# A change to a kernel

A Trainium2 kernel in Tile. Each change is traced through the code before it is run; then its result is given, and at the end why.

## The inputs

From the reference program:

~~~python
D_MODEL = 1024
BATCH = 1
SEQ = 1024
DEPTH = 1
D_MIX = D_MODEL
HG_HEADS = 4
HG_DK = 128
HG_DV = 128
HG_WIDTH = HG_HEADS * HG_DV
HG_CHUNK = 64
SG_GROUPS = 4
SG_CH = 128
SG_WIDTH = SG_GROUPS * SG_CH
SG_CHUNK = 128
IN_COLS = 3 * HG_HEADS * HG_DK + HG_WIDTH + 2 * SG_WIDTH
SPLIT_POINTS = (HG_HEADS * HG_DK, 2 * HG_HEADS * HG_DK, 2 * HG_HEADS * HG_DK + HG_WIDTH,
                2 * HG_HEADS * HG_DK + 2 * HG_WIDTH)
MOE_GROUPS = 4
MOE_EXPERTS_PER_GROUP = 8
MOE_EXPERTS = MOE_GROUPS * MOE_EXPERTS_PER_GROUP
MOE_TOP_K = 2
MOE_HIDDEN = 512
MOE_BLOCK = 128
ALPHA = (2.0 * DEPTH) ** 0.25
BETA = (8.0 * DEPTH) ** -0.25
LN_EPS = 1e-5
RMS_EPS = 1e-6
kernel_name = "hymba_hgrn2_gmlp_hiermoe_deepnorm_adaln"
_first_inputs = setup_inputs
_narrow_inputs = setup_inputs
~~~

The reference program's inputs, by name, type and shape:

~~~text
x: float32 [1, 1024, 1024]
c: float32 [1, 1024]
w_ada: float32 [1, 1024, 6144]
b_ada: float32 [1, 6144]
w_in: float32 [1, 1024, 3072]
lb_logits: float32 [2, 512]
hg_norm_w: float32 [1, 128]
sg_ln_g: float32 [1, 512]
sg_ln_b: float32 [1, 512]
sg_w: float32 [1, 4, 128, 128]
sg_b: float32 [1, 4, 128]
w_out: float32 [1, 1024, 1024]
ln1_g: float32 [1, 1024]
ln1_b: float32 [1, 1024]
router_group_w: float32 [1, 1024, 4]
router_group_b: float32 [1, 4]
router_expert_w: float32 [1, 4, 1024, 8]
router_expert_b: float32 [1, 4, 8]
w_up: float32 [1, 32, 1024, 1024]
w_down: float32 [1, 32, 512, 1024]
ln2_g: float32 [1, 1024]
ln2_b: float32 [1, 1024]
~~~

## The kernel

This version passes the check below. Parts that the changes do not touch are left out, as marked.

~~~python
from collections import deque
from contextlib import ExitStack
import concourse.bass as bass
import concourse.tile as tile
from concourse import mybir
from concourse.bass import ds
from concourse._compat import with_exitstack
F32 = mybir.dt.float32
F32R = mybir.dt.float32r
BF16 = mybir.dt.bfloat16
I32 = mybir.dt.int32
U32 = mybir.dt.uint32
U8 = mybir.dt.uint8
AF = mybir.ActivationFunctionType
OP = mybir.AluOpType
AX = mybir.AxisListType
PSUM = bass.MemoryType.PSUM
ALPHA = 2.0 ** 0.25
LN_EPS = 1e-5
RMS_EPS = 1e-6
P = 128
T = 1024
D = 1024
# ... lines 24 to 55 stand in the diff
MX = (2, 0, 0, 2)
MG = 1
M0 = 2
G1 = 5
G2 = 7
W8 = 0
WM = 0
# ... lines 63 to 73 left out
COLS = [slice(0, 512), slice(512, 1024)]
@with_exitstack
def tile_hybrid_moe_layer(
    ctx: ExitStack, tc: tile.TileContext,
    x: bass.AP, c: bass.AP, w_ada: bass.AP, b_ada: bass.AP, w_in: bass.AP, lb_logits: bass.AP,
    hg_norm_w: bass.AP, sg_ln_g: bass.AP, sg_ln_b: bass.AP, sg_w: bass.AP, sg_b: bass.AP,
    w_out: bass.AP, ln1_g: bass.AP, ln1_b: bass.AP, rg_w: bass.AP, rg_b: bass.AP,
    re_w: bass.AP, re_b: bass.AP, w_up: bass.AP, w_down: bass.AP, ln2_g: bass.AP, ln2_b: bass.AP,
    out: bass.AP,
):
    nc = tc.nc
    V, S, G, PE = nc.vector, nc.scalar, nc.gpsimd, nc.tensor
    dram = ctx.enter_context(tc.tile_pool(name="dram", bufs=1, space=bass.MemoryType.DRAM))
# ... lines 87 to 96 left out
    ps = start.enter_context(tc.tile_pool(name="ps0", bufs=1, space=PSUM, reuse_waits="tile"))
    ctx.enter_context(tc.manual_schedule())
    pools = [(ps, 2)]
# ... lines 100 to 107 left out
    def row_bcast(ap, n):
        return bass.AP(tensor=ap.tensor, offset=ap.offset, ap=[[0, P], [1, n]])
    def load(dst, src):
        nc.sync.dma_start(dst, src)
    QP, Fg, TL, Vv_ = (p1.tile([P, 2048], F32, name=n) for n in ("QP", "Fg", "TL", "Vv"))
    vec = [p1.tile([P, 1024], F32, name=f"vec{i}") for i in range(5)]
    wct, sgc = (wsg[:, sl].rearrange("p (h t) -> p h t", h=NH) for sl in (slice(0, 512), slice(512, 1024)))
    g2p = cst([P, 1024], F32, "g2p")
# ... lines 116 to 118 left out
    h2d = dram.tile([T, D], F32, name="h2d")
    xad = dram.tile([T + P, D], F32, name="xad")
    wd = dram.tile([2 * T, 1], F32, name="wd")
# ... lines 122 to 138 left out
    wraw = [p2.tile([P, 2, 512], F32, name=f"wr{k}") for k in range(3)]
# ... lines 140 to 157 left out
    def w_split(u):
        if u < len(units):
            hi, lo, w = (t[:, :, 256 * (u in LATE):] for t in (whi[u % 2], wlo[u % 2], wraw[u % 3]))
            S.activation(hi, w, AF.Copy)
            (G if u % 3 == 2 and u > W8 else V).tensor_tensor(lo, w, hi, op=OP.subtract)
# ... lines 163 to 167 left out
    def xw_split(k):
        w = x_raw(k // 2)[:, k % 2]
        S.activation(xhi[:, k % 2], w, AF.Copy)
        G.tensor_tensor(xlo[:, k % 2], w, xhi[:, k % 2], op=OP.subtract)
    def w_split_row(k):
        u, j = divmod(k, 2)
        hi, lo, w = (t[:, j] for t in (whi[u % 2], wlo[u % 2], wraw[u % 3]))
        S.activation(hi, w, AF.Copy)
        (V if k in WV else G).tensor_tensor(lo, w, hi, op=OP.subtract)
# ... lines 177 to 190 left out
    G.iota(jp, pattern=[[1, P]], base=0, channel_multiplier=-1)
    ident = cst([P, P], F32, "ident")
    V.tensor_scalar(ident, jp, 0.0, None, op0=OP.is_equal)
    ones = cst([P, P], F32, "ones")
    V.memset(ones, 1.0)
    ptr = sm((P, 24))
    PE.transpose(ptr, small, ident[0:24, 0:24])
# ... lines 198 to 200 left out
    S.activation(cact, sv[:, 0:8], AF.Silu)
# ... lines 202 to 208 left out
    def ada1_sum(j, ks):
        w, ac = ada1_tile(j), ada1_acc(j)
        for k in ks:
# ... lines 212 to 216 left out
        if ks[-1] == 7 and MG:
            V.tensor_tensor(ac[:, 0], ac[:, 0], ac[:, 1], op=OP.add)
    def ada1_turn(j):
        p, ac = sm((P, 2)), ada1_acc(j)
        for a in range(2):
            for k in range(2 - MG):
                PE.matmul(p[:, a:a + 1], ac[:, k, a * P:(a + 1) * P], ones[:, 0:1], start=k == 0, stop=k == 1 - MG)
        return p
    def h_turn(half, k):
        p = sm()
        for i in range(4):
            PE.transpose(p[:, i * P:(i + 1) * P], x_tile(half, k)[:, i], ident)
        return p
    htmp = [vec[4][:, sl] for sl in COLS]
    def h_hi(k, p, between=lambda: None):
        S.activation(hTh[k], p, AF.Identity, bias=sh1[:, k:k + 1], scale=sc1[:, k:k + 1])
        between()
        S.activation(htmp[k % 2], p, AF.Identity, bias=sh1[:, k:k + 1], scale=sc1[:, k:k + 1])
    def h_lo(k):
        V.tensor_tensor(hTl[k], htmp[k % 2], hTh[k], op=OP.subtract)
# ... lines 237 to 249 left out
    def tl(lv, pair):
        if lv == 0:
            t, o, n = Fg, 0, 2048
        elif lv < 7:
# ... lines 254 to 257 left out
    def diag(c4):
# ... lines 259 to 261 left out
        V.tensor_tensor(Ab[c4], p, ident[:, None, :].to_broadcast([P, 4, P]), op=OP.mult)
        if c4 % 2:
            sl = slice((c4 // 2) * 1024, (c4 // 2 + 1) * 1024)
            V.tensor_tensor(QP[:, sl], QP[:, sl], Fg[:, sl], op=OP.mult)
    def level(lv, c4):
# ... lines 267 to 269 left out
        for hd in range(4):
            PE.matmul(p[:, hd], chd(KS)[:, c4, hd],
                      chd(QP)[:, c4, hd].rearrange("p (b two i) -> p b two i", two=2, i=h)[:, :, 1, :],
                      start=True, stop=True)
        V.copy_predicated(Ab[c4].rearrange("p d (b two i) -> p d b two i", two=2, i=h)[:, :, :, 1, :],
                          masks[lv].rearrange("p (b i) -> p b i", i=h)[:, None].to_broadcast([P, 4, nb, h]), p)
        if c4 % 2:
            pr = c4 // 2
            sl = slice(pr * 1024, (pr + 1) * 1024)
            tv = tl(lv, pr).rearrange("p (b two) -> p b two", two=2)
            n2 = 512 >> lv
            qv = QP[:, sl].rearrange("p (b two i) -> p b two i", two=2, i=h)[:, :, 1, :]
            kv = KS[:, sl].rearrange("p (b two i) -> p b two i", two=2, i=h)[:, :, 0, :]
# ... lines 283 to 285 left out
    def hgrn_items():
        items = [lambda c4=c4: diag(c4) for c4 in range(4)]
        for lv in range(7):
            items += [lambda lv=lv, c4=c4: level(lv, c4) for c4 in range(4)]
        return items
# ... lines 291 to 294 left out
    def out_items(half):
        def turn_k(c4):
            pk = sm((P, 4, P))
            for hd in range(4):
                PE.transpose(pk[:, hd], chd(KS)[:, c4, hd], ident)
            S.activation(KT, pk, AF.Copy)
        def mix(c4):
# ... lines 302 to 308 left out
            S.activation(ya, p, AF.Copy)
            S.activation(sq, p, AF.Square)
            V.tensor_reduce(r, sq, axis=AX.X, op=OP.add)
# ... lines 312 to 325 left out
        def scale(c4):
# ... lines 327 to 330 left out
        def turn_y(c4):
            pt = sm((P, 4, P))
            for hd in range(4):
                PE.transpose(pt[:, hd], ya[:, hd], ident)
            S.activation(yA[half][:, :, c4 * P:(c4 + 1) * P], pt, AF.Copy)
        last = half == 1
        items = []
        for c4 in range(5):
            if c4:
                items.append(lambda c4=c4: scale(c4 - 1))
            if c4 < 4 and not (last and c4 == 3):
                items.append(lambda c4=c4: turn_k(c4))
            else:
                items.append(lambda: None)
# ... lines 345 to 356 left out
    def gmlp_norms():
        def stats():
            for i in range(4):
                V.bn_aggr(vmv[:, i], vst[:, i])
            sd = vmv[:, :, 1]
            V.tensor_scalar(sd, sd, LN_EPS, None, op0=OP.add)
            S.activation(sd, sd, AF.Sqrt)
        def norm():
            sd = vmv[:, :, 1]
# ... lines 366 to 384 left out
    def ada2_step(i):
        k, j = divmod(i, 4)
        w = halves(y1a)[i % 2]
        if i < 4:
            S.activation(av[j], w, AF.Copy, scale=cact[:, k:k + 1])
        elif j:
            S.activation(w, w, AF.Copy, scale=cact[:, k:k + 1])
# ... lines 392 to 403 left out
    def ada2_items():
        st = {}
        def bc(j):
            r = []
            for sl in COLS:
                p = sm()
                PE.matmul(p, ones, av[j][:, sl], start=True, stop=True)
                r.append((p, sl))
# ... lines 412 to 415 left out
        def b():
            for p, sl in bc(0):
                S.activation(g1p[:, sl], p, AF.Identity, bias=1.0)
# ... lines 419 to 423 left out
        def d():
# ... lines 425 to 427 left out
            S.activation(vag, vag, AF.Copy, scale=ALPHA)
            S.activation(vab, vab, AF.Copy, scale=ALPHA)
        return [a, b, lambda: None, c_, d]
    before = cst([P, P], BF16, "before")
# ... lines 432 to 442 left out
    def const_small():
        ptr = sm((P, 16))
        PE.transpose(ptr, small2, ident[0:16, 0:16])
        V.tensor_copy(sv[:, 24:40], ptr)
    def const_lb():
        l0, l1 = sv[:, 24:28], sv[:, 28:32]
        V.tensor_tensor(lm, l0, l1, op=OP.max)
        V.tensor_tensor(le[:, 0], l0, lm, op=OP.subtract)
        V.tensor_tensor(le[:, 1], l1, lm, op=OP.subtract)
# ... lines 452 to 456 left out
    def const_iotas():
        si = uu_[:, 256:320].bitcast(I32)
        G.iota(si, pattern=[[0, 64]], base=0, channel_multiplier=1)
        for lv in range(7):
            h = 1 << lv
            ti = uu_[:, 320 + 64 * lv:384 + 64 * lv].bitcast(I32)
            G.iota(ti, pattern=[[2 * h, 64 // h], [1, h]], base=h, channel_multiplier=0)
        imp = dict(allow_small_or_imprecise_dtypes=True)
        G.iota(iota, pattern=[[1, 256]], base=0, channel_multiplier=0, **imp)
        G.iota(pv, pattern=[[1, 1]], base=0, channel_multiplier=1, **imp)
        G.iota(aid1, pattern=[[256, 8], [1, 2]], base=1, channel_multiplier=2, **imp)
        G.iota(thr, pattern=[[128, 7]], base=128, channel_multiplier=0, **imp)
        G.iota(gcol, pattern=[[1, 4], [0, 8]], base=0, channel_multiplier=0, **imp)
# ... lines 470 to 483 left out
    def const_router():
        V.tensor_scalar(sent, pv, 2.0, 2.0 * T + 1.0, op0=OP.mult, op1=OP.add)
        V.tensor_scalar(before, jp, 0.0, None, op0=OP.is_gt)
# ... lines 487 to 496 left out
    def const_gmlp():
        upto = uu_[:, 128:256]
        V.tensor_scalar(upto, jp, 0.0, None, op0=OP.is_ge)
        pw = sm((P, NH, P))
        for g in range(NH):
            PE.transpose(pw[:, g], sgraw[:, g, :], ident)
        V.tensor_tensor(wct, pw, upto[:, None, :].to_broadcast([P, NH, P]), op=OP.mult)
    def const_gmlp2():
        pr = sm((P, NH, P))
        PE.matmul(pr, ones, wct, start=True, stop=True)
# ... lines 507 to 515 left out
    def warm():
        for _ in range(WM):
            PE.matmul(ax[1], ones, x_tile(0, 0).rearrange("p i n -> p (i n)"), start=True, stop=True)
    def first_mm(k, part=range(6)):
        u, j = divmod(k, 2)
        for i in part:
            p, hi, lo = (a[i], whi[u % 2], wlo[u % 2]) if i < 4 else (ax[i - 4], xhi, xlo)
            sl = slice(i % 4 * P, (i % 4 + 1) * P)
# ... lines 524 to 528 left out
    def unit_mm(u, a, after, part=range(4)):
        half, b, kc = units[u]
        hi, lo = whi[u % 2], wlo[u % 2]
        for i in part:
            sl = slice(i * P, (i + 1) * P)
# ... lines 534 to 545 left out
    def evac(half, b, i, p):
        pc = p.rearrange("p (c t) -> p c t", c=4)
        if b == 0:
            S.activation(chd(QP)[:, :, i], pc, AF.Silu)
        elif b == 1:
# ... lines 551 to 554 left out
        elif b == 2:
            S.activation(Vv[:, i], p, AF.Copy)
        elif b == 3:
            S.activation(gs[:, i], p, AF.Silu)
            g3 = gs[:, i].rearrange("p (h v) -> p h v", h=4)
            G.tensor_tensor(g3, g3, gnw[:, None, :].to_broadcast([P, 4, P]), op=OP.mult)
        elif b == 5:
# ... lines 562 to 611 left out
    for u, (half, b, kc) in enumerate(units):
        if u < 4:
            continue
        if u == 4:
            start.close()
            pools[0] = (proj.enter_context(tc.tile_pool(name="ps", bufs=1, space=PSUM, reuse_waits="tile")), 4)
# ... lines 618 to 652 left out
        if u == 27:
            while bg:
                run_bg()
        unit_mm(u, a, after, range(2, 4) if u in LATE else range(4))
# ... lines 657 to 659 left out
        if kc == 3:
            if b == 1:
                bg.extend(hgrn_items())
            elif b == 3:
                bg.extend(out_items(half))
            elif b == 5:
                bg.extend(gmlp_norms())
            elif half == 0 and b == 4:
                bg.extend(gmlp_mixes(0))
    while bg:
        run_bg()
    gs0, gs1 = halves(gs_)
    ring = more + [wsg, gs0] + [h for t in (vn_, y0a, y0b, y1a, uu_) for h in halves(t)] + [gs1]
    RAW = []
    SEQ = [(0, k) for k in range(8)]
# ... lines 675 to 680 stand in the diff
    def w_rows(x, k):
        return wup[x, k * P:(k + 1) * P, :] if k < 8 else wdown[x, (k - 8) * P:(k - 7) * P, :]
    def w_at(e, k):
        if e < FIXED:
            return w_rows(e, k)
        if e not in reg:
            reg[e] = nc.values_load(ordp[0:1, e:e + 1], engines=[mybir.EngineType.SP], min_val=0, max_val=NE - 1,
                                    skip_runtime_bounds_check_because="there are 32 experts")
        return w_of(reg[e], k)
    def w_of(x, k):
        return (wup[ds(x, 1), k * P:(k + 1) * P, :] if k < 8 else wdown[ds(x, 1), (k - 8) * P:(k - 7) * P, :])[0]
# ... lines 692 to 697 stand in the diff
            late.popleft()(unused.popleft())
    proj.close()
    outp = ExitStack()
# ... lines 701 to 709 stand in the diff
        wl.append(pw.tile([P, 1024], F32R, name=f"wl{k}"))
    ps3 = outp.enter_context(tc.tile_pool(name="ps3", bufs=1, space=PSUM, reuse_waits="tile"))
    pa = [ps3.tile([P, 512], F32, name=f"pa{n}") for n in range(2)]
    pl = ps3.tile([P, 40], F32, name="pl")
    pr = ps3.tile([P, NE], F32, name="pr")
    ptab = ps3.tile([P, 256], F32, name="tab")
    def sm(shape=(P, 512)):
# ... lines 717 to 721 left out
    nhp = cst([P, NE], I32, "nhp")
    aidp = cst([P, 2, NE], I32, "aidp")
    tokp = cst([P, 2, NE], I32, "tokp")
# ... lines 725 to 735 left out
    G.memset(beside[:, 0:FIXED], 2)
    G.memset(beside[:, BIG].rearrange("p (g j) -> p g j", j=4)[:, :, 0], 2)
    G.iota(place, pattern=[[1, NE]], base=0, channel_multiplier=0, **imp)
    G.iota(place[:, FIXED:BIG.start], pattern=[[1, BIG.start - FIXED]], base=8, channel_multiplier=0, **imp)
    G.iota(spread[:, :, 0], pattern=[[1, 5]], base=FIXED, channel_multiplier=0, **imp)
    G.iota(spread[:, :, 1:4], pattern=[[3, 5], [1, 3]], base=5 + BIG.start, channel_multiplier=0, **imp)
# ... lines 742 to 747 left out
    def y_split(tt):
        half, c4 = divmod(tt, 4)
        yh, yl = yhb[tt % 2], ylb[tt % 2]
        for i, y in enumerate((yA[half], yB[half])):
            ysl = y[:, :, c4 * P:(c4 + 1) * P]
            S.activation(yh[:, 4 * i:4 * i + 4], ysl, AF.Copy)
            V.tensor_tensor(yl[:, 4 * i:4 * i + 4], ysl, yh[:, 4 * i:4 * i + 4], op=OP.subtract)
# ... lines 755 to 759 left out
    def o_mm(tt, n, ks, p=None, sl=None):
        yh, yl = yhb[tt % 2], ylb[tt % 2]
        p, sl = (pa[n], COLS[n]) if sl is None else (p, sl)
        for k in ks:
            PE.matmul(p, yh[:, k], wh[k][:, sl], start=k == 0, stop=False)
            PE.matmul(p, yh[:, k], wl[k][:, sl], start=False, stop=False)
            PE.matmul(p, yl[:, k], wh[k][:, sl], start=False, stop=k == 7)
    def o_sum(tt, n):
        r, sl = rt(tt), COLS[n]
# ... lines 769 to 771 left out
    def ln_a(b, st=None):
        V.bn_aggr(mv1[:, b], st1[:, b] if st is None else st)
        S.activation(mv1[:, b, 1:2], mv1[:, b, 1:2], AF.Sqrt, bias=eps)
    def ln_b(b):
        mu, sd = mv1[:, b, 0:1], mv1[:, b, 1:2]
        V.reciprocal(sd, sd)
        V.scalar_tensor_tensor(mu, mu, -1.0, sd, op0=OP.mult, op1=OP.mult)
        return mu, sd
    def quarter(q):
        return slice(q * 256, (q + 1) * 256)
    def o_sum_last(q, p):
        r, sl = rt(7), quarter(q)
# ... lines 784 to 786 left out
    def o_mod_last():
        r, h2 = rt(7), h2t(7)
        mu, sd = mv1[:, 1, 0:1], mv1[:, 1, 1:2]
        def a(sl):
            V.scalar_tensor_tensor(h2[:, sl], r[:, sl], mu, vA[:, sl], op0=OP.subtract, op1=OP.mult)
        def b(sl):
            V.scalar_tensor_tensor(h2[:, sl], h2[:, sl], sd, vB[:, sl], op0=OP.mult, op1=OP.add)
        return [lambda: a(COLS[0]), lambda: V.reciprocal(sd, sd), lambda: b(COLS[0]),
                lambda: a(COLS[1]), lambda: b(COLS[1])]
    def o_norm_last():
        S.activation(rt(7), rt(7), AF.Identity, bias=mv1[:, 1, 0:1], scale=mv1[:, 1, 1:2])
    def o_norm(tt):
        r = rt(tt)
        nm, rs = ln_b(tt % 2)
        for sl in COLS:
            S.activation(r[:, sl], r[:, sl], AF.Identity, bias=nm, scale=rs)
    def o_mod(tt, n):
        r, h2, sl = rt(tt), h2t(tt), COLS[n]
# ... lines 805 to 808 left out
        G.tensor_tensor(xa, rt(tt), vag, op=OP.mult)
        G.tensor_tensor(xa, xa, vab, op=OP.add)
        if tt < 7:
            x_store(tt)
    def x_store(tt):
        xa = halves(Vv_)[tt % 2]
        G.dma_start(xad[tt * P:(tt + 1) * P, :], xa)
        if tt == 0:
            G.dma_start(xad[T:T + P, :], xa)
    def o_router(tt):
        PE.matmul(pl, ones[0:1, :], rb, start=True, stop=False)
# ... lines 820 to 824 left out
    def o_turn(tt, n):
        p = sm((P, 4, P))
        for i in range(4):
            k = 4 * n + i
            PE.transpose(p[:, i], h2t(tt)[:, k * P:(k + 1) * P], ident)
        S.activation(h2T[tt % 2][:, 4 * n:4 * n + 4], p, AF.Copy)
# ... lines 831 to 834 left out
    def o_keep_logits(tt, pl=pl):
        S.activation(gl8[:, tt], pl[:, 0:4], AF.Copy)
    def route(tt, pl=pl):
# ... lines 838 to 854 left out
        def rows():
            V.tensor_tensor(Rt, iota[:, None, 0:P].to_broadcast([P, 2, P]),
                            pc2[:, 0, :, None].to_broadcast([P, 2, P]), op=OP.is_equal)
        def cols(kk):
            V.tensor_scalar(Ct[:, kk], iota, pc2[:, 1, kk:kk + 1], aid1[:, tt, kk:kk + 1], op0=OP.is_equal, op1=OP.mult)
        def table():
            for kk in range(2):
                PE.matmul(ptab, Rt[:, kk], Ct[:, kk], start=(tt == 0 and kk == 0), stop=(tt == 7 and kk == 1),
                          skip_group_check=True)
        first = [
# ... lines 865 to 874 left out
        second = [
            lambda: V.tensor_tensor(rk2, E, pr[:, None, :].to_broadcast([P, 2, NE]), op=OP.mult),
            lambda: V.tensor_tensor(esum, esum, E, op=OP.add),
            lambda: V.tensor_reduce(rk, rk2, axis=AX.X, op=OP.add),
            lambda: V.tensor_tensor(ge, rk[:, :, None].to_broadcast([P, 2, 7]),
                                    thr[:, None, :].to_broadcast([P, 2, 7]), op=OP.is_ge),
            lambda: V.tensor_reduce(bk, ge, axis=AX.X, op=OP.add),
            lambda: V.scalar_tensor_tensor(pc2[:, 1], bk, 32.0, idf, op0=OP.mult, op1=OP.add),
            lambda: V.scalar_tensor_tensor(pc2[:, 0], bk, -128.0, rk, op0=OP.mult, op1=OP.add),
            rows, lambda: cols(0), lambda: cols(1)]
        return first, ranks, second, table
    def weights():
        gx = sct([P, 8, 4], F32, "gx")
        pe = sct([P, 8, 2], F32, "pe")
        den = sct([P, 2, 8], F32, "den")
        V.tensor_tensor(gx, gl8, gm8[:, :, 0:1].to_broadcast([P, 8, 4]), op=OP.subtract)
        V.tensor_tensor(pe, em8[:, :, 0:2], em8[:, :, 0:1].to_broadcast([P, 8, 2]), op=OP.subtract)
        S.activation(gx, gx, AF.Exp)
        S.activation(pe, pe, AF.Exp)
        V.tensor_reduce(den[:, 0], gx, axis=AX.X, op=OP.add)
        V.tensor_reduce(den[:, 1], pe, axis=AX.X, op=OP.add)
        V.tensor_tensor(den[:, 0], den[:, 0], den[:, 1], op=OP.mult)
        V.reciprocal(den[:, 0], den[:, 0])
        V.tensor_tensor(w12, pe, den[:, 0, :, None].to_broadcast([P, 8, 2]), op=OP.mult)
        nc.sync.dma_start(wd.rearrange("(t p k) o -> p t (k o)", p=P, k=2), w12)
    def run(ops, m=None):
        for _ in range(len(ops) if m is None else min(m, len(ops))):
            ops.pop(0)()
# ... lines 903 to 905 left out
    def wo_split(k):
        S.activation(wh[k], wo_raw[k % len(wo_raw)], AF.Copy)
        (G if k in WK else V).tensor_tensor(wl[k], wo_raw[k % len(wo_raw)], wh[k], op=OP.subtract)
# ... lines 909 to 923 left out
    for tt in range(1, 8):
# ... lines 925 to 928 left out
        first, ranks, second, table = todo if todo else ([], lambda: None, [], lambda: None)
        run(o_sum(tt - 1, 1))
        ln_a((tt - 1) % 2)
        run(first, 5)
        o_norm(tt - 1)
        run(first)
# ... lines 935 to 948 left out
        else:
# ... lines 950 to 954 left out
            p3 = sm((P, 256))
            o_mm(7, 1, range(5), p3, quarter(3))
            o_logits(6)
            o_mm(7, 1, range(5, 8), p3, quarter(3))
        table()
        todo = route(tt - 1)
        for _ in range({2: 6, 4: 4, 6: 5}.get(tt, 0)):
# ... lines 962 to 986 stand in the diff
    def g2p_sum(n):
        PE.matmul(pa[n], ones, g2p[:, COLS[n]], start=True, stop=True)
    def g2p_done():
# ... lines 990 to 1008 stand in the diff
    g2p_sum(0)
    spin(K1, 1)
    run(mods, 1)
    run(first, 1)
    run(mods, 2)
    o_turn(7, 0)
    run(first, 1)
    run(mods, 1)
    run(first)
# ... lines 1018 to 1025 left out
    o_keep_logits(7, pl7)
    if GE:
        g2p_done()
    o_norm_last()
    table()
    xg = halves(KS)
    for t in xg:
# ... lines 1033 to 1040 stand in the diff
    run(first)
    ranks()
    run(second)
    pc = sm((P, NE))
    for kk in range(2):
        PE.matmul(pc, ones_b, esum[:, kk], start=kk == 0, stop=kk == 1)
    table()
# ... lines 1048 to 1051 left out
    V.tensor_scalar(nbf, pc, 127.0, None, op0=OP.add)
    V.tensor_copy(nb, nbf)
    V.tensor_single_scalar(nh, nb, 4, op=OP.logical_shift_right)
    V.tensor_copy(nhp[:, 0:FIXED], nh[:, 0:FIXED])
# ... lines 1056 to 1058 left out
    def entries(dst, src, z):
        V.tensor_scalar(z, src, 0.0, sent, op0=OP.is_equal, op1=OP.mult)
        V.scalar_tensor_tensor(dst, src, -1.0, z, op0=OP.add, op1=OP.add)
    def tokens(sl):
        V.tensor_single_scalar(tokp[:, :, sl], aidp[:, :, sl], 1, op=OP.logical_shift_right)
    entries(aidp[:, :, 0:FIXED], tab[:, 0:2, 0:FIXED], z[:, 0:2 * FIXED].rearrange("p (b e) -> p b e", b=2))
    tokens(slice(0, FIXED))
    def count(src, x, engines, most):
        return nc.values_load(src[0:1, x:x + 1], engines=engines or mybir.ALL_ENGINES, min_val=0, max_val=most,
                              skip_runtime_bounds_check_because="there are 1024 tokens")
    def gather(t, tcol, rows=slice(0, P)):
        G.indirect_dma_start(out=t[rows], out_offset=None, in_=h2d,
                             in_offset=bass.IndirectOffsetOnAxis(ap=tcol[rows], axis=0),
                             bounds_check=T - 1, oob_is_err=False)
    def by_size(n, f, base=0):
        with tc.If(n > base + 9) as some:
            with tc.If(n > base + 11) as many:
                f(slice(0, P))
            with many.Else():
                with tc.If(n > base + 10) as more:
                    f(slice(0, 64))
                with more.Else():
                    f(slice(0, 48))
        with some.Else():
            with tc.If(n > base + 8) as more:
                f(slice(0, 32))
            with more.Else():
                f(slice(0, 16))
    def rows_of(e):
        return count(nhp, e, [mybir.EngineType.Pool], 71)
    def gather_first(e):
        if e < NE:
            by_size(rows_of(e), lambda rows: gather(xg[e % 2], tokp[:, 0, e:e + 1], rows))
    gather_first(0)
    gather_first(1)
    spin(KW, 0)
    x_store(7)
# ... lines 1096 to 1124 stand in the diff
        V.tensor_tensor(m, kr, ident[0:32, 0:32], op=OP.mult)
        V.tensor_reduce(kcol, m, axis=AX.X, op=OP.add)
        entries(aidf, ptab[:, 0:64], z2)
        V.tensor_scalar(m, kr, kcol, None, op0=OP.is_gt)
        V.tensor_reduce(rank, m, axis=AX.X, op=OP.add)
        V.tensor_scalar(kcol, kcol, pv[0:32], 1.0 / 32.0, op0=OP.add, op1=OP.mult)
        V.tensor_scalar(perm, place[0:32], rank, None, op0=OP.is_equal)
        V.tensor_scalar(cb, ones[0:32], kcol, None, op0=OP.mult)
    def reorder():
        pt = tp()
        for b in range(2):
            PE.transpose(pt[0:32, b], aidf[:, b * NE:(b + 1) * NE], ident)
        S.activation(aT, pt[0:32, 0:2], AF.Copy)
        pq = tp()
        for b in range(2):
            PE.matmul(pq[:, 0, b * NE:(b + 1) * NE], aT[:, b], perm, start=True, stop=True)
        PE.matmul(pq[:, 0, 64:96], cb, perm, start=True, stop=True)
        PE.matmul(pq[0:1, 0, 96:128], pv[0:32], perm, start=True, stop=True)
        V.tensor_copy(ordp[:, rest], pq[0:1, 0, 96 + FIXED:128])
        V.tensor_copy(aidp[:, :, rest], pq[:, 0, 0:64].rearrange("p (b e) -> p b e", b=2)[:, :, rest])
        V.tensor_scalar(nbp, pq[:, 0, 64:96], 127.0, None, op0=OP.add)
# ... lines 1146 to 1378 stand in the diff
        free = list(unused)
        for e in range(NE):
            done = 1 + (e in TWO)
            ne = count(nbl, e, None, 8)
            with tc.If(ne > done):
                x = e if e < FIXED else count(ordp, e, None, NE - 1)
                with tc.For_i(done, ne, 1) as j:
                    V.tensor_copy(icol[:, 1:2], aid[:, ds(j * NE + x, 1)])
                    V.tensor_single_scalar(icol[:, 0:1], icol[:, 1:2], 1, op=OP.logical_shift_right)
                    gather(xg[2], icol[:, 0:1])
# ... lines 1389 to 1408 stand in the diff
        nc.sync.dma_start(rt[tt], xad[tt * P:(tt + 1) * P, :])
    st8 = p4.tile([P, 8, 2, 6], F32, name="st8")
    mv8 = p4.tile([P, 8, 2], F32, name="mv8")
    def t_ops(tt):
        r, mode = rt[tt], TMODE[tt]
        mu, sd = mv8[:, tt, 0:1], mv8[:, tt, 1:2]
        def moments():
            for n, sl in enumerate(COLS):
                V.bn_stats(st8[:, tt, n], r[:, sl])
        def root(scale=1.0):
            S.activation(sd, sd, AF.Sqrt, bias=eps, scale=scale)
        def shift():
            if TSTAT[tt] == "V":
                V.scalar_tensor_tensor(mu, mu, -1.0, sd, op0=OP.mult, op1=OP.mult)
            else:
                V.tensor_tensor(mu, mu, sd, op=OP.mult)
        def part(q, sl, fused, e):
# ... lines 1426 to 1428 left out
            elif q:
                V.scalar_tensor_tensor(r[:, sl], r[:, sl], sd, v[:, sl], op0=OP.mult, op1=OP.add)
            else:
                V.scalar_tensor_tensor(r[:, sl], r[:, sl], mu, v[:, sl],
                                       op0=OP.subtract if TSTAT[tt] == "V" else OP.add, op1=OP.mult)
        def both(q):
            e = {"p": (G, G), "F": (V, V), "A": (G, V), "B": (V, G), "X": (V, V), "q": (G, G)}[mode][q]
            for sl in COLS if tt == 7 else [slice(0, D)]:
                part(q, sl, mode == "F", e)
                if q and tt == 7:
                    nc.sync.dma_start(out[0, tt * P:(tt + 1) * P, sl], r[:, sl])
            if q and tt < 7:
                nc.sync.dma_start(out[0, tt * P:(tt + 1) * P, :], r)
# ... lines 1442 to 1450 stand in the diff
            ops.append(lambda: V.tensor_scalar(r, r, mu, sd, op0=OP.subtract if TSTAT[tt] == "V" else OP.add,
                                               op1=OP.mult))
        elif mode != "F":
            ops += [shift, lambda: S.activation(r, r, AF.Identity, bias=mu, scale=sd)]
        return ops + [lambda: both(0), lambda: both(1)]
    t_all = [t_ops(tt) for tt in range(8)]
# ... lines 1457 to 1461 left out
def kernel(**inputs):
# ... lines 1463 to 1467 left out
    for name in _INS:
        a = np.ascontiguousarray(inputs[name])
        arrays[f"in_{name}"] = a
        args.append(nc.dram_tensor(f"in_{name}", a.shape, mybir.dt.from_np(a.dtype), kind="ExternalInput").ap())
    o = nc.dram_tensor("out_0", (1, T, D), F32, kind="ExternalOutput").ap()
# ... lines 1473 to 1476 left out
~~~

## The check

Each version is built for the chip and then run in the instruction-level simulator with its race detector on. The run must end, and the outputs must be finite and agree with the reference within bounds. A version can fail by a data race, a semaphore race, a deadlock, NaN or inf, wrong values, a read of memory that it has not written, or a refusal by the build. The simulator fills memory that was never written with NaN and refuses most reads of bytes that still belong to an earlier tile. Tile gives a tile its slot at its first write; tiles of one tag take their slots in the order in which the code first writes them, while other ready work may be reordered; a deadlock over slots is found when the kernel is built.

## Change 1, to the kernel above

~~~diff
--- before.py
+++ after.py
@@ -24,32 +24,11 @@
 NH = 4
 HALF = 512
 NE = 32
-RING = 17
-EARLY = 7
+PE_RING = 17
+P4_RING = 7
 FIXED = 3
 BIG = slice(5, 25)
 CO = (1, 2)
-LEAD = 5
-ENDS = {3: 0, 7: 4, 11: 8}
-NS = LEAD + max(k - q + 1 for k, q in ENDS.items())
-POOLK = (1, 3, 6, 10)
-S0 = 8
-S1 = 10
-SI = 10
-GA = 10
-TF = 4
-TH = 2
-GS = 0
-FS = 2
-HS = 8
-TH2 = 5
-TS = 11
-WT = (0, 3)
-WG = 1
-CA = 2
-RE = 3
-HOLD = (9, 10)
-ALONE = (0, NE - 1)
 HL = 5
 WK = (6,)
 WR = 1
@@ -675,6 +654,7 @@
     for e in range(1, NE):
         SEQ += [(e, k) for k in range(8)] + [(e - 1, k) for k in range(8, 12)]
     SEQ += [(NE - 1, k) for k in range(8, 12)]
+    ordered = []
     unused = deque(ring)
     late = deque()
     reg = {}
@@ -692,6 +672,8 @@
     def eload():
         i = len(RAW)
         if i < len(SEQ):
+            if SEQ[i][0] >= FIXED and not ordered:
+                return
             RAW.append(unused.popleft())
             load(RAW[i], w_at(*SEQ[i]))
         elif late:
@@ -701,9 +683,9 @@
     p3 = ctx.enter_context(tc.tile_pool(name="p3", bufs=1, side="right", reuse_waits="tile"))
     Rt = p3.tile([P, 2, P], F32R, name="Rt")
     Ct = p3.tile([P, 2, 256], F32R, name="Ct")
-    yhb, ylb = ([p3.tile([P, 8, P], F32R, name=f"{n}{i}") for i in range(2)] for n in ("yh", "yl"))
     whp = ExitStack()
     pw = whp.enter_context(tc.tile_pool(name="pw", bufs=1, side="right", reuse_waits="tile"))
+    yhb, ylb = ([pw.tile([P, 8, P], F32R, name=f"{n}{i}") for i in range(2)] for n in ("yh", "yl"))
     wh, wl = [], []
     for k in range(8):
         wh.append(pw.tile([P, 1024], F32R, name=f"wh{k}"))
@@ -962,25 +944,13 @@
             eload()
     whp.close()
     pe = ctx.enter_context(tc.tile_pool(name="pe", bufs=1, side="right", reuse_waits="tile"))
-    ehi, elo = [], []
-    for i in range(8):
-        ehi.append(pe.tile([P, 1024], F32R, name=f"ehi{i}"))
-        elo.append(pe.tile([P, 1024], F32R, name=f"elo{i}"))
-    W, N = {}, {}
+    ext = [pe.tile([P, 8, P], F32, name=f"ext{i}") for i in range(3)]
+    for i in range(PE_RING):
+        unused.append(pe.tile([P, 1024], F32, name=f"pring{i}"))
+    for i in range(PE_RING):
+        eload()
+    N = {}
     TWO = [*range(FIXED), *range(BIG.start, BIG.stop, 4)]
-    def split(raw, j, eng):
-        S.activation(ehi[j], raw, AF.Copy)
-        eng.tensor_tensor(elo[j], raw, ehi[j], op=OP.subtract)
-        return ehi[j], elo[j]
-    def split_early(i, eng):
-        S.activation(ehi[i], RAW[i], AF.Copy)
-        if eng:
-            split_rest(i, eng)
-    def split_rest(i, eng):
-        eng.tensor_tensor(elo[i], RAW[i], ehi[i], op=OP.subtract)
-        W[i] = ehi[i], elo[i]
-        unused.append(RAW[i])
-        eload()
     def spin(n, bank):
         for _ in range(n):
             PE.matmul(pa[bank][:, 0:256], ones, g2p[:, 0:256], start=True, stop=True)
@@ -990,19 +960,14 @@
         for n, sl in enumerate(COLS):
             S.activation(g2p[:, sl], pa[n], AF.Identity, bias=1.0)
     pl7 = sm((P, 40))
-    split_early(0, G)
-    split_early(1, G)
     o_keep_logits(6)
     first, ranks, second, table = todo
     run(o_sum_last(2, p2))
     run(first, 2)
-    split_early(2, G)
-    split_early(3, G)
     for op in o_sum_last(3, p3):
         op()
         run(first, 1)
     ln_a(1, st4)
-    split_early(4, G)
     run(first, 1)
     mods = o_mod_last()
     PE.matmul(pl7, ones[0:1, :], rb, start=True, stop=False)
@@ -1033,8 +998,6 @@
         if ZM:
             G.memset(t, 0.0)
     o_keep(7)
-    for i in range(5, EARLY):
-        split_early(i, None)
     if not GE:
         g2p_done()
     first, ranks, second, table = route(7, pl7)
@@ -1096,29 +1059,19 @@
     entries(aid, ptab, z)
     mixer.close()
     p4 = ctx.enter_context(tc.tile_pool(name="p4", bufs=1, reuse_waits="tile"))
-    ehi.append(p4.tile([P, 1024], F32R, name="ehi8"))
-    elo.append(p4.tile([P, 1024], F32R, name="elo8"))
     eyo = [p4.tile([P, 1024], F32, name=f"yo{i}") for i in range(2)]
-    ecp = p4.tile([P, 1024], F32, name="ecp")
     act, act2 = (p4.tile([P, 512], F32, name=n) for n in ("act", "act2"))
     xg.append(p4.tile([P, 1024], F32, name="xg2"))
-    exh = yhb + [p4.tile([P, 8, P], F32R, name="exh")]
-    for i in range(len(ring), RING):
+    for i in range(P4_RING):
         unused.append(p4.tile([P, 1024], F32, name=f"ring{i}"))
         eload()
-    exl = ylb + [p4.tile([P, 8, P], F32R, name="exl")]
-    ehh, ehl, ehl2 = (p4.tile([P, 4, P], F32R, name=n) for n in ("ehh", "ehl", "ehl2"))
-    ehh2 = Ct.rearrange("p a (b n) -> p (a b) n", b=2)
+    eh, eh2 = (p4.tile([P, 4, P], F32, name=n) for n in ("eh", "eh2"))
     *wr, wr2 = (p4.tile([P, 1], F32, name=f"wr{i}") for i in range(3))
-    few, many = (p4.tile([P, NE], F32, name=n) for n in ("few", "many"))
     kr, m, perm, cb = (act2[0:32, o:o + n] for o, n in ((0, 32), (32, 32), (64, 32), (96, 128)))
     kcol, rank = act2[0:32, 224:225], act2[0:32, 225:226]
     aidf, z2, nbp = act2[:, 226:290], act2[:, 290:354], act2[:, 354:386]
     aT = act[0:32, 0:256].rearrange("p (b n) -> p b n", b=2)
     rest = slice(FIXED, NE)
-    def sizes(sl):
-        V.tensor_scalar(few[:, sl], nhp[:, sl], 11.5, None, op0=OP.is_lt)
-        V.tensor_scalar(many[:, sl], nhp[:, sl], 11.5, None, op0=OP.is_gt)
     def places():
         V.scalar_tensor_tensor(kr, pc[0:32], 32.0, iota[0:32, 0:NE], op0=OP.mult, op1=OP.subtract)
         V.tensor_scalar(kr[:, 0:FIXED], iota[0:32, 0:FIXED], -1.0, 1.0e6, op0=OP.mult, op1=OP.add)
@@ -1146,233 +1099,187 @@
         tokens(rest)
         V.tensor_copy(nbp.bitcast(I32), nbp)
         V.tensor_single_scalar(nhp[:, rest], nbp.bitcast(I32)[:, rest], 4, op=OP.logical_shift_right)
-        sizes(rest)
         V.tensor_single_scalar(nbl, nhp, 3, op=OP.logical_shift_right)
         V.tensor_tensor(nb, nbl, beside, op=OP.is_gt)
         V.tensor_reduce(nmax, nb, axis=AX.X, op=OP.max)
     nmax = cst([P, 1], I32, "nmax")
-    sizes(slice(0, FIXED))
     places()
-    split_rest(5, V)
-    for t in (*xg[2:], ecp, *wr, wr2):
+    for t in (*xg[2:], *eyo, act, *wr, wr2):
         G.memset(t, 0.0)
     outp.close()
     ps4 = ctx.enter_context(tc.tile_pool(name="ps4", bufs=1, space=PSUM, reuse_waits="tile"))
-    pup, pup2, pdn = ([ps4.tile([P, 512], F32, name=f"{t}{n}") for n in range(2)] for t in ("up", "ov", "dn"))
+    pup, pup2, pdn = (ps4.tile([P, 2, 512], F32, name=t) for t in ("up", "ov", "dn"))
     def tp():
         return ps4.tile([P, 4, P], F32, name="tp", bufs=2)
-    def ahead(i):
-        if i < len(SEQ) and i not in W:
-            W[i] = split(RAW[i], i % NS, G if SEQ[i][1] in POOLK else V)
-            unused.append(RAW[i])
-            eload()
     def gather_second(e):
         if e in TWO:
             n = rows_of(e)
             with tc.If(n > 15):
                 by_size(n, lambda rows: gather(xg[2], tokp[:, 1, e:e + 1], rows), 8)
-    def turn(b, x=None):
-        ps = []
+    def turn_tokens(b):
         for n in range(2):
-            p = tp() if x is None else pdn[n].rearrange("p (j t) -> p j t", j=4)
+            p = tp()
             for j in range(4):
                 k = 4 * n + j
                 PE.transpose(p[:, j], xg[b][:, k * P:(k + 1) * P], ident)
-            ps.append(p)
-        for n in range(2):
-            sl = slice(4 * n, 4 * n + 4)
-            if x is None:
-                S.activation(exh[b][:, sl], ps[n], AF.Copy)
+            if n:
+                V.tensor_copy(ext[b][:, 4:8], p)
             else:
-                S.activation(exh[b][:, sl, 0:64], ps[n][:, :, 0:64], AF.Copy)
-                S.activation(exh[b][:, sl, 64:], ps[n][:, :, 64:], AF.Copy, scale=many[:, x:x + 1])
-            V.tensor_tensor(exl[b][:, sl], ps[n], exh[b][:, sl], op=OP.subtract)
-            if x == 0 or x and n:
-                sl = slice(4 * n * (x == 0), 4 * n + 4)
-                V.scalar_tensor_tensor(exh[b][:, sl, 64:], exl[b][:, sl, 0:64], few[:, x:x + 1], exh[b][:, sl, 64:],
-                                       op0=OP.mult, op1=OP.add)
+                S.activation(ext[b][:, 0:4], p, AF.Copy)
     def turn_first(e):
         if e < NE:
-            b = e % 2
-            turn(b, e)
+            turn_tokens(e % 2)
             gather_first(e + 2)
-    def mm(p, xh, xl, w, first, last):
-        for n in range(2):
-            for q, (x, y) in enumerate(((xh, w[0]), (xh, w[1]), (xl, w[0]))):
-                PE.matmul(p[n], x, y[:, COLS[n]], start=first and q == 0, stop=last and q == 2)
-    def up(b, p, ks, w):
+    def turn_second(e):
+        if e in TWO:
+            with tc.If(N[e] > 15):
+                turn_tokens(2)
+    def gate_up(w, m, j):
+        return w.rearrange("p (a b n) -> p a b n", a=2, b=m)[:, :, j]
+    def up_whole(p, x, ks, w):
         for k in ks:
-            mm(p, exh[b][:, k], exl[b][:, k], w[k], k == 0, k == 7)
-    def up_main(b, k, w, parts):
-        for n in range(2):
-            for q in parts:
-                PE.matmul(pup[n], exh[b][:, k], w[q][:, COLS[n]], start=k + q == 0, stop=k + q == 8)
-    def up_low(b, ks, w):
+            for h in range(2):
+                PE.matmul(p[:, h], x[:, k], gate_up(w[k], 2, h), start=k == 0, stop=k == 7)
+    def up_parts(m, p, x, ks, w):
+        r = P // m
+        o = p[:, 0].rearrange("p (a n) -> p a n", a=2)[:, :, 0:512 // m]
+        for k in ks:
+            for j in range(m):
+                PE.matmul(o[j * r:(j + 1) * r], x[:, k, 0:r], gate_up(w[k], m, j), start=k == 0, stop=k == 7)
+    def down_whole(p, h, ks, w):
         for k in ks:
             for n in range(2):
-                PE.matmul(pup[n], exl[b][:, k], w[k][0][:, COLS[n]], start=False, stop=False)
-    def down(p, ks, w, hh, hl):
+                PE.matmul(p[:, n], h[:, k - 8], w[k][:, COLS[n]], start=k == 8, stop=k == 11)
+    def down_parts(m, p, h, ks, w):
+        r, c = P // m, 4 // m
         for k in ks:
-            mm(p, hh[:, k - 8], hl[:, k - 8], w[k], k == 8, k == 11)
+            j, i = divmod(k - 8, c)
+            for q in range(m):
+                PE.matmul(p[q * r:(q + 1) * r, 0, 0:D // m], h[:, i, j * r:(j + 1) * r],
+                          w[k][:, q * (D // m):(q + 1) * (D // m)], start=k == 8, stop=k == 11)
+    def by_parts(n, whole, parts):
+        with tc.If(n > 9) as some:
+            with tc.If(n > 11) as many:
+                whole()
+            with many.Else():
+                parts(2)
+        with some.Else():
+            parts(4)
+    def up(e, ks, w):
+        b = e % 2
+        def whole():
+            up_whole(pup, ext[b], ks, w)
+            if e in TWO:
+                with tc.If(N[e] > 15):
+                    up_whole(pup2, ext[2], ks, w)
+        by_parts(N[e], whole, lambda m: up_parts(m, pup, ext[b], ks, w))
+    def down(e, ks, w):
+        p = pd(e)
+        def whole():
+            down_whole(p, eh, ks, w)
+            if e in TWO:
+                with tc.If(N[e] > 15):
+                    down_whole(pup2, eh2, ks, w)
+        by_parts(N[e], whole, lambda m: down_parts(m, p, eh, ks, w))
     def pd(e):
         return pup2 if e == NE - 1 and e not in TWO else pdn
     def hidden(a, p):
-        S.activation(a, p[0], AF.Silu)
-        V.tensor_tensor(a, p[1], a, op=OP.mult)
-    def up_copy(e):
-        for n in range(2):
-            S.activation(ecp[0:64, COLS[n]], pup[n][64:128], AF.Copy, scale=few[0:64, e:e + 1])
-    def gate(e):
-        return act2 if e == NE - 1 and e not in TWO else eyo[e % 2][:, 0:512]
-    def up_sum(e, n):
-        V.tensor_tensor((act, gate(e))[n], pup[n], ecp[:, COLS[n]], op=OP.add)
-    def up_silu():
-        S.activation(act, act, AF.Silu)
-    def up_gate(e):
-        V.tensor_tensor(act, gate(e), act, op=OP.mult)
-    def turn_hidden(a, hh, hl, parts=1):
-        m = 4 // parts
-        for q in range(parts):
-            p = tp()
-            sl = slice(q * m, (q + 1) * m)
-            for j in range(q * m, (q + 1) * m):
-                PE.transpose(p[:, j], a[:, j * P:(j + 1) * P], ident)
-            S.activation(hh[:, sl], p[:, sl], AF.Copy)
-            V.tensor_tensor(hl[:, sl], p[:, sl], hh[:, sl], op=OP.subtract)
+        a = a.rearrange("p (h n) -> p h n", h=2)
+        S.activation(a, p[:, :, 0:256], AF.Silu)
+        V.tensor_tensor(a, p[:, :, 256:512], a, op=OP.mult)
+    def turn_hidden(a, h):
+        p = tp()
+        for j in range(4):
+            PE.transpose(p[:, j], a[:, j * P:(j + 1) * P], ident)
+        S.activation(h, p, AF.Copy)
     def gather_weight(e, kk):
         G.indirect_dma_start(out=(wr2 if kk else wr[e % 2]), out_offset=None, in_=wd,
                              in_offset=bass.IndirectOffsetOnAxis(ap=aidp[:, kk, e:e + 1], axis=0),
                              bounds_check=2 * T - 1, oob_is_err=False)
-    def finish(yo, p, w, tcol, size=None, base=0):
-        for n in range(2):
-            V.scalar_tensor_tensor(yo[:, COLS[n]], p[n], w, g2p[:, COLS[n]], op0=OP.mult, op1=OP.mult)
-        def scatter(rows):
-            G.indirect_dma_start(out=xad, out_offset=bass.IndirectOffsetOnAxis(ap=tcol[rows], axis=0),
-                                 in_=yo[rows], in_offset=None, bounds_check=T + P - 1, oob_is_err=True,
-                                 compute_op=OP.add)
-        if size is None:
-            scatter(slice(0, P))
-        else:
-            by_size(size, scatter, base)
-    def up_rest(e, ks, w):
-        if e not in TWO:
-            with tc.If(N[e] > 11):
-                up_low(e % 2, ks, w)
-            return
-        with tc.If(N[e] > 11):
-            with tc.If(N[e] > 15) as two:
-                up_low(e % 2, ks, w)
-                up(2, pup2, ks, w)
-            with two.Else():
-                up_low(e % 2, ks, w)
-    def turn_second(e):
-        if e not in TWO:
-            return
-        with tc.If(N[e] > 15):
-            turn(2)
+    def result(yo, p, w, m=1):
+        r, c = P // m, D // max(m, 2)
+        for n in range(max(m, 2)):
+            rows, src = slice(0, r), (p[n * r:(n + 1) * r, 0, 0:c] if m > 1 else p[:, n])
+            V.scalar_tensor_tensor(yo[rows, n * c:(n + 1) * c], src, w[rows], g2p[rows, n * c:(n + 1) * c],
+                                   op0=OP.mult, op1=OP.mult)
+    def scatter(yo, tcol, rows):
+        G.indirect_dma_start(out=xad, out_offset=bass.IndirectOffsetOnAxis(ap=tcol[rows], axis=0),
+                             in_=yo[rows], in_offset=None, bounds_check=T + P - 1, oob_is_err=True,
+                             compute_op=OP.add)
+    def finish(e):
+        yo = eyo[e % 2]
+        by_parts(N[e], lambda: result(yo, pd(e), wr[e % 2]), lambda m: result(yo, pd(e), wr[e % 2], m))
+        by_size(rows_of(e), lambda rows: scatter(yo, tokp[:, 0, e:e + 1], rows))
     def hidden_second(e):
-        if e not in TWO:
-            return
-        with tc.If(N[e] > 15):
-            hidden(act2, pup2)
+        if e in TWO:
+            with tc.If(N[e] > 15):
+                hidden(act2, pup2)
     def turn_hidden_second(e):
-        if e not in TWO:
-            return
-        with tc.If(N[e] > 15):
-            gather_weight(e, 1)
-            turn_hidden(act2, ehh2, ehl2)
-    def down_second(e, ks, w):
-        if e not in TWO:
-            return
-        with tc.If(N[e] > 15):
-            down(pup2, ks, w, ehh2, ehl2)
+        if e in TWO:
+            with tc.If(N[e] > 15):
+                gather_weight(e, 1)
+                turn_hidden(act2, eh2)
     def finish_second(e):
-        if e not in TWO:
-            return
-        with tc.If(N[e] > 15):
-            finish(eyo[1 - e % 2], pup2, wr2, tokp[:, 1, e:e + 1], N[e], 8)
+        if e in TWO:
+            with tc.If(N[e] > 15):
+                yo = eyo[1 - e % 2]
+                result(yo, pup2, wr2)
+                by_size(N[e], lambda rows: scatter(yo, tokp[:, 1, e:e + 1], rows), 8)
     l2 = []
     def late_v(t):
         nc.sync.dma_start(t, row_bcast((ln2_g, ln2_b)[len(l2)], 1024))
         l2.append(t)
     late.extend([late_v] * 2)
+    def count_all(e):
+        N[e] = count(nhp, e, [mybir.EngineType.PE, mybir.EngineType.DVE]
+                     + [mybir.EngineType.Activation, mybir.EngineType.Pool] * (e in TWO), 71)
+    place_of = {ek: i for i, ek in enumerate(SEQ)}
+    def weights_of(e, ks):
+        return {k: RAW[place_of[e, k]] for k in ks}
+    def release(e, ks):
+        for k in ks:
+            unused.append(RAW[place_of[e, k]])
+            eload()
+    for n in range(2):
+        PE.matmul(pup[:, n], ones, g2p[:, COLS[n]], start=True, stop=True)
+    count_all(0)
     turn_first(0)
-    for i in range(6, EARLY):
-        split_rest(i, V)
     gather_second(0)
-    def count_all(e):
-        N[e] = count(nhp, e, [mybir.EngineType.PE] + [mybir.EngineType.Activation, mybir.EngineType.DVE,
-                                                      mybir.EngineType.Pool] * (e in TWO), 71)
-    count_all(0)
     turn_second(0)
-    for i, (e, k) in enumerate(SEQ):
-        if k == FS and e > 1:
-            finish_second(e - 2)
-        if (k != 7 or e not in ALONE) and not (e == NE - 2 and k in HOLD):
-            ahead(i + LEAD)
-        if i == RE:
+    def last_of(e):
+        down(e, range(8, 12), weights_of(e, range(8, 12)))
+        release(e, range(8, 12))
+        finish(e)
+        finish_second(e)
+    for e in range(NE):
+        up(e, range(4), weights_of(e, range(4)))
+        release(e, range(4))
+        if e == 0:
             reorder()
-        if k < 8:
-            b = e % 2
-            if k == CA and e + 1 < NE:
-                count_all(e + 1)
-            up_main(b, k, W[i], (0, 1) if k < 7 else (0,))
-            if k == TH and e:
-                turn_hidden(act, ehh, ehl, 2)
-            if k == TF:
-                turn_first(e + 1)
-            if (e, k) == WT:
-                weights()
-            if k == WG and e:
-                gather_weight(e - 1, 0)
-            if k == TH2 and e:
-                turn_hidden_second(e - 1)
-            if k in ENDS:
-                up_rest(e, range(ENDS[k], k + 1), {q: W[i - k + q] for q in range(ENDS[k], k + 1)})
-            if k == 7:
-                up_main(b, k, W[i], (1,))
-                up_copy(e)
-                if e in ALONE:
-                    up_sum(e, 0)
-                    up_sum(e, 1)
-                    up_silu()
-                    up_gate(e)
-                    ahead(i + LEAD)
-                    hidden_second(e)
-                if e == 0:
-                    turn_second(1)
-            if k == GS:
-                gather_second(e + 1)
-        else:
-            down(pd(e), [k], {k: W[i]}, ehh, ehl)
-            if e + 1 < NE:
-                if k == 8 and e == NE - 2:
-                    gather_weight(e + 1, 0)
-                if k == S0 and e + 1 not in ALONE:
-                    up_sum(e + 1, 0)
-                if k == S1 and e + 1 not in ALONE:
-                    up_sum(e + 1, 1)
-                if k == SI and e + 1 not in ALONE:
-                    up_silu()
-                if k == GA and e + 1 not in ALONE:
-                    up_gate(e + 1)
-                if k == HS and e + 1 not in ALONE:
-                    hidden_second(e + 1)
-            if k == TS and e + 2 < NE:
-                turn_second(e + 2)
-            if k in ENDS:
-                down_second(e, range(ENDS[k], k + 1), {q: W[i - k + q] for q in range(ENDS[k], k + 1)})
-            if k == 11:
-                if e == NE - 2:
-                    turn_hidden(act, ehh, ehl, 2)
-                    for q in HOLD:
-                        ahead(i + q - 11 + LEAD)
-                finish(eyo[e % 2], pd(e), wr[e % 2], tokp[:, 0, e:e + 1], rows_of(e))
-                if e == NE - 2:
-                    finish_second(e)
-                    turn_hidden_second(e + 1)
-                elif e == NE - 1:
-                    finish_second(e)
+            ordered.append(True)
+            while unused and len(RAW) < len(SEQ):
+                eload()
+            weights()
+        if e + 1 < NE:
+            count_all(e + 1)
+        if e:
+            turn_hidden(act, eh)
+            turn_hidden_second(e - 1)
+            gather_weight(e - 1, 0)
+        up(e, range(4, 8), weights_of(e, range(4, 8)))
+        release(e, range(4, 8))
+        hidden(act, pup)
+        hidden_second(e)
+        turn_first(e + 1)
+        if e:
+            last_of(e - 1)
+        if e + 1 < NE:
+            gather_second(e + 1)
+            turn_second(e + 1)
+    gather_weight(NE - 1, 0)
+    turn_hidden(act, eh)
+    turn_hidden_second(NE - 1)
+    last_of(NE - 1)
     icol = cst([P, 2], I32, "icol")
     most = count(nmax, 0, None, 1)
     with tc.If(most > 0):
@@ -1389,20 +1296,20 @@
                     G.indirect_dma_start(out=wr2, out_offset=None, in_=wd,
                                          in_offset=bass.IndirectOffsetOnAxis(ap=icol[:, 1:2], axis=0),
                                          bounds_check=2 * T - 1, oob_is_err=False)
-                    turn(2)
+                    turn_tokens(2)
                     w = {}
                     for k in range(12):
-                        t = free[k % len(free)]
+                        t = w[k] = free[k % len(free)]
                         G.dma_start(t, w_of(x, k) if e >= FIXED else w_rows(e, k))
-                        w[k] = split(t, k % NS, V)
                         if k < 8:
-                            up(2, pup2, [k], w)
+                            up_whole(pup2, ext[2], [k], w)
                         else:
-                            down(pdn, [k], w, ehh2, ehl2)
+                            down_whole(pdn, eh2, [k], w)
                         if k == 7:
                             hidden(act2, pup2)
-                            turn_hidden(act2, ehh2, ehl2)
-                    finish(eyo[0], pdn, wr2, icol[:, 0:1])
+                            turn_hidden(act2, eh2)
+                    result(eyo[0], pdn, wr2)
+                    scatter(eyo[0], icol[:, 0:1], slice(0, P))
     l2g, l2b = l2
     rt = [unused.popleft() for _ in range(8)]
     for tt in range(8):
@@ -1442,9 +1349,9 @@
         if TSTAT[tt] == "V":
             ops = [moments, lambda: V.bn_aggr(mv8[:, tt], st8[:, tt]), root]
         else:
-            ops = [lambda: S.activation(ecp, r, AF.Copy, accum_out=mu),
+            ops = [lambda: S.activation(eyo[0], r, AF.Copy, accum_out=mu),
                    lambda: V.tensor_scalar(mu, mu, -1.0 / D, None, op0=OP.mult),
-                   lambda: S.activation(ecp, r, AF.Square, bias=mu, accum_out=sd),
+                   lambda: S.activation(eyo[0], r, AF.Square, bias=mu, accum_out=sd),
                    lambda: root(1.0 / D)]
         ops.append(lambda: V.reciprocal(sd, sd))
         if mode == "q":
~~~

### Trace

1. Hunks in order.
- Constants: `RING`, `EARLY` and the scheduling constants go; `PE_RING = 17`, `P4_RING = 7` come.
- `ordered = []`; `eload` returns early for experts `>= FIXED` until `ordered` is filled.
- `yhb`, `ylb` move from `p3` to `pw`, which closes at `whp.close()`.
- Pool `pe`: 16 `ehi`/`elo` tiles become 3 `ext` tiles and 17 `pring` tiles; the split helpers and `split_early` calls go.
- Pool `p4`: `ehi8`, `elo8`, `ecp`, `exh`, `exl`, `ehh`, `ehl`, `ehl2`, `few`, `many` go; 7 ring tiles, `eh`, `eh2` come.
- Memsets now cover `eyo` and `act`. `pup`, `pup2`, `pdn` become `[P, 2, 512]` tiles of two banks each.
- New fp32 matmul paths `up_whole`, `up_parts`, `down_whole`, `down_parts`, chosen by `by_parts`; new `hidden`, `result`, `finish`; a new expert loop with `release`; two priming matmuls into `pup`.
- The overflow loop uses the new helpers; the tail uses `eyo[0]` in place of `ecp`.

2. Space. Right side, per partition: `pe` was 16 × 4 KiB = 64 KiB and is now 20 × 4 = 80 KiB; `p3` loses four 4 KiB tiles, 16 KiB. Net zero. `p4` loses 8 + 4 + 8 + 6 = 26 KiB and gains 4 KiB plus 28 KiB of ring, less the old `RING - len(ring)` tiles. The length of `more` is left out, so no total can be formed. PSUM: 2 + 2 + 2 + `tp` at `bufs=2` = 8 banks, exactly full.

3. Ring bookkeeping. Entries of `SEQ` before expert 3: (0, 0..7), (1, 0..7), (0, 8..11), (2, 0..7), (1, 8..11) = 32, so index 32 is (3, 0). Excluding `more`, `ring` holds 2 + 10 + 1 = 13 tiles; with 17 + 7 that is at least 37. Loads stall at index 32 until `reorder()` writes `ordp` and `ordered.append(True)` runs, so `values_load(ordp...)` comes after its writer. At e = 1 `weights_of(1, range(4))` needs indices 8..11, which are loaded. Each `release` follows the matmuls that read those tiles and frees four tiles for four loads. At the end all but the two `late_v` tiles return, which is enough for `free` and the eight `rt`.

4. Column layout. `gate_up(w, m, j)` picks column block j of the gate half and of the up half. In `up_whole`, `p[:, h]` = [gate 256h.. | up 256h..]; `hidden` takes silu of 0:256 and multiplies by 256:512, giving hidden in natural order. For m = 2: r = 64, `o` covers all of bank 0, rows 64j hold hidden block j; `act[:, 0:256]` is valid. Transpose i, columns 64j.., holds hidden 256j + 128i = 128(2j + i), and `divmod(k - 8, 2)` gives the same (j, i). For m = 4: r = 32, columns 0:128 and 256:384 of bank 0; transpose 0, columns 32j.. holds hidden 128j, matching `divmod(k - 8, 1)`. The thresholds fit: `nh` = (count + 127) >> 4, so nh ≤ 9 means ≤ 32 tokens and nh ≤ 11 means ≤ 64.

5. Accumulation flags. In `up_parts` each j has `start=k == 0` on its own partitions: 0/32/64/96 or 0/64. The Trainium skill, "PSUM — Partial Sum Buffer", states that `first_mm` clears bits per bank and written quadrant and that groups in different quadrants are independent. The groups do not clear each other. The same page allows column tiles to share a bank; all these matmuls contract over 128 partitions from partition 0, so there is one row tile. Between `up(e, range(4))` and `up(e, range(4, 8))` only `tp` is written by TensorE, so the open group survives.

6. Unwritten PSUM? `hidden(act, pup)` reads both banks whole even after `up_parts`. The priming `PE.matmul(pup[:, n], ones, g2p[:, COLS[n]], ...)` writes both banks first, and the stale values are finite and land in transposes that `down_parts` never takes. `result` with m = 4 reads `p[n*32:(n+1)*32, 0, 0:256]`, exactly what `down_parts` wrote. Its PSUM input starts at partition 32n, while its SBUF inputs `w[rows]` and `g2p[rows, ...]` both start at 0, so the SBUF start partitions agree. Whether the build accepts fp32 matmuls with output at partition 96 the Trainium skill does not say.

7. Order of the main loop. Trip e = 0: `up`, `reorder` (reads `act[0:32, 0:256]` as `aT` and `act2` before `hidden` overwrites them), `hidden(act, pup)`, `hidden_second(0)`, `turn_first(1)`, `gather_second(1)`, `turn_second(1)`. Trip e = 1: `turn_hidden(act, eh)` takes expert 0's hidden, then `hidden` writes expert 1's, and `last_of(0)` reads `eh`, still expert 0's. `pup` is read by `hidden` before the next `up` restarts it. `ext[e % 2]` is rewritten by `turn_first(e + 1)` only for the other parity. `pup2` runs: `up(e)`, `hidden_second(e)`, `down(e - 1)`, `finish_second(e - 1)`, `up(e + 1)`, each read before the next write. `gather_first(3)` at e = 0 follows `reorder()`, which writes `tokp[rest]`. Last trip: 31 is not in `TWO`, `pd(31)` is `pup2`, written by `down` then read by `result`.

8. Engines inside the conditions. `count_all` loads N[e] on PE and DVE, plus Activation and Pool for `TWO`. `up` and `down` hold PE work only. `finish` has DVE under N[e] and Pool under `rows_of(e)`. `turn_second`, `hidden_second`, `turn_hidden_second` and `finish_second` run only for `TWO`, where all four engines hold the value.

9. `finish_second` on its own: `by_size(N[e], ..., 8)` scatters `eyo[1 - e % 2]`, just written on all rows by `result(yo, pup2, wr2)`. `scatter` has `bounds_check=T + P - 1`; the sentinel `aid` = 2p + 2049 − 1 gives token 1024 + p, inside `xad`'s extra rows, which are unique per row. Scatters name the whole of `xad`, so Tile orders them against each other and against the tail's `rt` loads.

10. Weights `wd`. `weights()` runs at e = 0, and the first `gather_weight` is at e = 1. `wr`, `wr2` are memset for skipped rows.

11. Overflow loop. `w[k] = free[k % len(free)]` with `len(free)` well above 12, so each k has its own tile. `ecp` is gone from the printed tail; `eyo[0]` is a dead output there, ordered after the last scatter by its tile history. `yhb` is last used by `o_mm(7, ...)` before `whp.close()` in the printed lines; lines 935 to 954 are partly left out.

12. Weighing. No printed line gives a certain fault: indices, quadrants and read-after-write order all closed. The riskiest new access is the whole-bank read of `pup` in `hidden` after a partial `up_parts`, closed by the priming matmuls. What stays open is the `p4` space total and the build's acceptance of the tiled fp32 matmuls, either of which would show as a refusal. The forecast is a pass.

Verdict before the run: it passes the check (chance of passing: 62 in 100).

### Result

The version passed the check. It also gave the right result on a Trainium2 chip.

## Why change 1 passed

A near version read memory that it had not written, or went out of bounds:

~~~text
RuntimeError: Attempt to read data for psum tensor up_4278 (id: 209) accessed memory that's potentially conflicting with
  - pa0_2942 (line 694, id: 181)
  - pa1_2943 (line 694, id: 182)
~~~

From that version to this one:

~~~diff
--- before.py
+++ after.py
@@ -1241,4 +1241,6 @@
             unused.append(RAW[place_of[e, k]])
             eload()
+    for n in range(2):
+        PE.matmul(pup[:, n], ones, g2p[:, COLS[n]], start=True, stop=True)
     count_all(0)
     turn_first(0)
~~~

The riskiest access is `hidden(act, pup)`. It runs unconditionally and reads `p[:, :, 0:256]` and `p[:, :, 256:512]`, which is both banks on all 128 partitions. `up_parts` writes only `p[:, 0]`: all 512 columns for m = 2, and columns 0:128 and 256:384 for m = 4. For an expert with `N[e]` ≤ 11 (at most 64 tokens), bank 1 is not written, and with `N[e]` ≤ 9 neither are columns 128:256 and 384:512 of bank 0. The priming loop `PE.matmul(pup[:, n], ones, g2p[:, COLS[n]], start=True, stop=True)` writes both banks under the name `up` before the first trip.

The near version lacks that loop. Its message names a read of `up_4278` conflicting with `pa0_2942` and `pa1_2943`, tiles of `ps3`, which `outp.close()` released before `ps4` opened. The reader is likely the `AF.Silu` activation in `hidden`; the message does not name it. The rule comes from the check and the message: most reads of bytes that still belong to an earlier tile are refused, this one among them.

The stale columns feed only transposes that `down_parts` skips, since `h[:, i, ...]` has i below `4 // m`. The near version on a chip: not run. Before the change, `up_main` wrote both `pup[n]` whole on every expert. `pdn` needs no priming, because `result` reads only what `down_parts` or `down_whole` wrote.

The trace in hindsight. The forecast was right. Step 6 decided it: it found the whole-bank read in `hidden` after `up_parts` and closed it with the priming matmuls, the same lines the near version lacks. The result settles both doubts of step 12: `p4` fits, and the build accepts the tiled fp32 matmuls. On step 6's open point, the Trainium skill, "TensorE: Matmul & The Clock Gate", lists tile positions 0/32/64/96 without naming a dtype. Step 2 formed no total for want of the unprinted length of `more`, step 3 needed only a lower bound without it, and step 11 rested on left-out lines before `whp.close()`. Step 9's "Tile orders them" assumed builder behaviour; the race detector's pass bears it out for this run.

To carry over. When a change makes matmuls fill a PSUM tile only partly on some `tc.If` branch while an unconditional instruction reads the whole tile, list the banks and columns each branch writes. Check that an earlier write under the new tile's name covers the rest, above all where the pool reuses a closed pool's banks.
